# A change to a kernel

A Trainium2 kernel in Tile. Each change is traced through the code before it is run; then its result is given, and at the end why.

## The inputs

From the reference program:

~~~python
D_MODEL = 1024
BATCH = 1
SEQ = 256
DEPTH = 2
N_EVEN = (DEPTH + 1) // 2
N_ODD = DEPTH // 2
D_PLE = 256
EPS = 1e-6
CONV_GROUPS = 8
CONV_GROUP_DIM = 64
CONV_DIM = CONV_GROUPS * CONV_GROUP_DIM
CONV_WIDTH = 3
GMLP_HEADS = 8
GMLP_HEAD_DIM = 64
GMLP_DIM = GMLP_HEADS * GMLP_HEAD_DIM
GMLP_CHUNK = 128
EVEN_IN = 3 * CONV_DIM + 2 * GMLP_DIM
EVEN_MIX = CONV_DIM + GMLP_DIM
MLA_HEADS = 8
MLA_NOPE = 64
MLA_ROPE = 32
MLA_V = 64
MLA_QK = MLA_NOPE + MLA_ROPE
Q_LORA = 384
KV_LORA = 256
ROPE_THETA = 10000.0
ATTN_BLOCK = 128
MLSTM_HEADS = 4
MLSTM_QK = 64
MLSTM_V = 128
MLSTM_CHUNK = 64
ODD_IN = Q_LORA + KV_LORA + MLA_ROPE + 2 * MLSTM_HEADS * MLSTM_QK + 2 * MLSTM_HEADS * MLSTM_V + 2 * MLSTM_HEADS
ODD_MIX = MLA_HEADS * MLA_V + MLSTM_HEADS * MLSTM_V
D_FF = -(-8 * D_MODEL // (3 * 256)) * 256
DEPTH_2 = 1
N_MIXERS = 4
CONV_WIDTH_2 = 31
HGRN_EXPAND = 128
HGRN_HEADS = D_MODEL // HGRN_EXPAND
HGRN_CHUNK = 64
POOL_WINDOWS = (2, 4, 8, 16)
SB_HEADS = 16
def setup_inputs(seed=0):
    out = dict(first_inputs(seed))
    for name, value in second_inputs(seed + 1).items():
        if name != "x":
            out[name + "_2"] = value
    return out
def setup_inputs(seed=0):
    import zlib
    import numpy as np
    out = dict(_drawn_inputs(seed))
    spreads = {}
    factors = {'g_ple': 4.353,
     'ev_g_v': 3.758,
     'od_g_qa': 8.0,
     'od_g_kva': 8.0,
     'od_g_q': 8.0,
     'od_g_k': 8.0,
     'od_g_mh': 4.839,
     'ada_b_2': 5.266,
     'norm_mix_g_2': 8.0,
     'norm_ffn_g_2': 5.127,
     'conv_b_in_2': 8.0,
     'conv_b_dw_2': 8.0,
     'conv_ln_g_2': 8.0,
     'conv_ln_b_2': 8.0,
     'moe_b_rg_2': 8.0,
     'moe_b_re_2': 22.256}
    for name, (base, spread) in spreads.items():
        noise = np.random.default_rng([zlib.crc32(name.encode()), seed]).standard_normal(out[name].shape)
        drawn = base * np.exp(spread * noise) if base else spread * noise
        out[name] = __import__('jax').numpy.asarray(drawn.astype(out[name].dtype))
    for name, factor in factors.items():
        out[name] = (out[name] * factor).astype(out[name].dtype)
    return out
~~~

## The kernel

This version passes the check below. Parts that the changes do not touch are left out, as marked.

~~~python
import math
from contextlib import ExitStack
import concourse.bass as bass
import concourse.tile as tile
from concourse import mybir
from concourse._compat import with_exitstack
F32 = mybir.dt.float32
F32R = mybir.dt.float32r
BF16 = mybir.dt.bfloat16
I32 = mybir.dt.int32
AF = mybir.ActivationFunctionType
ALU = mybir.AluOpType
# ... lines 13 to 23 left out
def kernel_body(ctx, tc, A, out, stop=None):
# ... lines 25 to 28 left out
    small = ctx.enter_context(tc.tile_pool(name="small", bufs=2))
    xp = ctx.enter_context(tc.tile_pool(name="xp", bufs=1))
    ring = ctx.enter_context(tc.tile_pool(name="ring", bufs=4))
    split = ctx.enter_context(tc.tile_pool(name="split", bufs=8, side="right"))
    dram = ctx.enter_context(tc.tile_pool(name="scratch", bufs=1, space=DRAM))
    ps_stack = ExitStack()
    ps = ps_stack.enter_context(tc.tile_pool(name="ps", bufs=1, space=PSUM))
    def psum(tag):
        return ps.tile([128, 512], F32, name=tag, tag=tag, bufs={"mm": 4, "tp": 2, "aux": 2}[tag])
    def act(o, i, f, scale=1.0, bias=0.0, accum_out=None):
        if accum_out is None:
            return S.activation(o, i, f, bias=bias, scale=scale)
        return S.activation(o, i, f, bias=bias, scale=scale, accum_out=accum_out)
    def tt(o, a, b, op, e=None):
        return (e or V).tensor_tensor(o, a, b, op=op)
    def ts(o, a, s1, s2, op0, op1=None, e=None):
        if op1 is None:
            return (e or V).tensor_scalar(o, a, s1, None, op0=op0)
        return (e or V).tensor_scalar(o, a, s1, s2, op0=op0, op1=op1)
    def stt(o, a, s, b, op0, op1, accum_out=None):
        if accum_out is None:
            return V.scalar_tensor_tensor(o, a, s, b, op0=op0, op1=op1)
        return V.scalar_tensor_tensor(o, a, s, b, op0=op0, op1=op1, accum_out=accum_out)
    def red(o, i, op):
        return V.tensor_reduce(o, i, op=op, axis=AX.X)
    MUL, ADD, SUB, MAX, MIN = ALU.mult, ALU.add, ALU.subtract, ALU.max, ALU.min
    BG_EVERY = 12
    count = [0]
    last_due = [0]
    fills = []
    pumping = [False]
    def pump(force=False):
        if pumping[0]:
            return
        pumping[0] = True
        while fills and (force or fills[0][0] <= count[0]):
            fills.pop(0)[1]()
        pumping[0] = False
    def fill(gap, fn):
        due = max(count[0], last_due[0]) + gap
        last_due[0] = due
        fills.append((due, fn))
    def flush():
        pump(force=True)
        last_due[0] = count[0]
    def mm(o, lhsT, rhs, start, stop_):
        T.matmul(o, lhsT, rhs, start=start, stop=stop_)
        if not pumping[0]:
            count[0] += 1
            if background and count[0] >= quiet[0] and count[0] % BG_EVERY == 0:
                background.pop(0)()
            pump()
    def mm3(o, x, w, start, stop_):
        mm(o, x[0], w[0], start, False)
# ... lines 83 to 96 stand in the diff
    background = []
    ada_raw = {}
    ada_steps = []
    def prep(between=None):
        j = at_[0]
        at_[0] += 1
        i, k0, nk = halves[j]
        n = seq[i][1]
        if k0 == 0:
            raws[0] = ring.tile([128, 2048], F32, name="raw", tag="raw")
            pieces = 2 if between else 1
            f = seq[i][0] * n
# ... lines 109 to 115 stand in the diff
        f = nk * n
        src = raws[0][:, k0 * n:k0 * n + f]
        act(hi[:, :f], src, AF.Copy)
        tt(lo[:, :f], src, hi[:, :f].bitcast(F32), SUB)
        for k in range(nk):
            ready[i, k0 + k] = j, hi[:, k * n:(k + 1) * n], lo[:, k * n:(k + 1) * n]
    def need(i, k):
# ... lines 123 to 135 stand in the diff
    xTl = xp.tile([128, 2, 8, 128], F32R, name="xTl", tag="xTl")
    ident = const.tile([128, 128], F32, name="ident")
    G.memset(ident, 1.0)
    G.affine_select(out=ident, in_=ident, pattern=[[1, 128]], compare_op=ALU.is_equal, fill=0.0,
                    base=0, channel_multiplier=-1)
    mhalf = const.tile([128, 32], F32, name="mhalf")
    G.memset(mhalf, -0.5)
    upper = const.tile([128, 128], F32, name="upper")
    G.memset(upper, 1.0)
    G.affine_select(out=upper, in_=upper, pattern=[[1, 128]], compare_op=ALU.is_ge, fill=0.0,
                    base=0, channel_multiplier=-1)
    supper = const.tile([128, 128], F32, name="supper")
    G.memset(supper, 1.0)
    G.affine_select(out=supper, in_=supper, pattern=[[1, 128]], compare_op=ALU.is_gt, fill=0.0,
                    base=0, channel_multiplier=-1)
    cmask = const.tile([128, 256], F32, name="cmask")
    G.memset(cmask, 0.0)
    G.affine_select(out=cmask[:, 128:], in_=cmask[:, 128:], pattern=[[-1, 128]], compare_op=ALU.is_ge,
                    fill=NEG, base=0, channel_multiplier=1)
    ones = const.tile([128, 128], F32, name="ones")
    G.memset(ones, 1.0)
    col, ncol = col_plan()
    vc = const.tile([128, ncol], F32, name="vc")
    S.dma_start(vc, A["cols"])
    pos_i = const.tile([128, 2], I32, name="pos_i")
    S.dma_start(pos_i, A["pos"])
    rowp, nrow = row_plan()
    rows = const.tile([128, nrow], F32, name="rows")
    G.dma_start(rows, row_bcast(A["rows"], nrow))
    def row(name):
        o, n = rowp[name]
        return rows[:, o:o + n]
    ws_stack = ExitStack()
    l0 = ws_stack.enter_context(tc.tile_pool(name="l0", bufs=1))
    wsT = l0.tile([128, 8, 128], F32, name="wsT")
    yTh = l0.tile([128, 2, 8, 128], F32R, name="yTh")
    yTl = l0.tile([128, 2, 8, 128], F32R, name="yTl")
    def t512(name, pool, bufs=2):
        return pool.tile([128, 512], F32, name=name, tag=name, bufs=bufs)
    x0T = {}
    for h in range(2):
        for g in range(2):
            x0T[h, g] = t512("cs" if h == 0 else "bs", l0).rearrange("p (k t) -> p k t", k=4)
    G.dma_start(wsT, A["wsT"])
    gv_row = l0.tile([128, 512], F32, name="gv_row")
    G.dma_start(gv_row, row_bcast(A["g_v"], 512))
    ada_row = dram.tile([1, 6 * D], F32, name="ada_row")
    rstd = [None, None]
    junk = const.tile([128, D], BF16, name="junk")
    def power(o, i, n):
        G.tensor_tensor(o, i, mhalf[:, :n], op=ALU.pow)
    def norm_stat(h, want_half=False):
        ss = small.tile([128, 1], F32, name="ss", tag=f"ss{h}")
        act(junk, X[:, h, :], AF.Square, accum_out=ss)
        ms = small.tile([128, 1], F32, name="ms", tag=f"ms{h}")
        ts(ms, ss, 1.0 / D, EPS, MUL, ADD)
        rs = small.tile([128, 2], F32, name="rs", tag=f"rs{h}")
        power(rs[:, 0:1], ms, 1)
        if want_half:
            tt(rs[:, 1:2], rs[:, 0:1], mhalf[:, 0:1], MUL, e=G)
        rstd[h] = rs
    def affine(dst, src, g, sc, bi=None):
        for i in range(4):
            k = 4 * g + i
            act(dst[:, i, :], src[:, i, :], AF.Identity, scale=sc[:, k:k + 1],
                bias=0.0 if bi is None else bi[:, k:k + 1])
    def x_split(h, g, gcol, src, bi=None):
        xf = small.tile([128, 4, 128], F32, name="xf", tag="xf")
        affine(xf, src, g, vc[:, gcol:gcol + 8] if isinstance(gcol, int) else gcol, bi)
        sl = slice(4 * g, 4 * g + 4)
        V.tensor_copy(xTh[:, h, sl, :], xf)
        tt(xTl[:, h, sl, :], xf, xTh[:, h, sl, :].bitcast(F32), SUB)
    def x_transpose(h, g, gcol):
        tp = psum("tp").rearrange("p (k t) -> p k t", k=4)
        for i in range(4):
            k = 4 * g + i
            T.transpose(tp[:, i, :], X[:, h, k * 128:(k + 1) * 128], ident)
        x_split(h, g, gcol, tp)
    def diag_rstd(h):
        dg = small.tile([128, 128], F32, name="dg", tag=f"dg{h}", bufs=1)
        ts(dg, ident, rstd[h][:, 0:1], None, MUL, e=G)
        return dg
    def x_scaled_t(tp, h, g, dg):
        for i in range(4):
            k = 4 * g + i
            T.matmul(tp[:, i, :], X[:, h, k * 128:(k + 1) * 128], dg, start=True, stop=True)
    QUIET = 30
    def boundary(h, gcol, want_half=False, gap=8):
        quiet[0] = count[0] + QUIET
        last_due[0] = count[0]
        fill(gap, lambda: x_transpose(h, 0, gcol))
        fill(3, lambda: x_transpose(h, 1, gcol))
        fill(2, lambda: norm_stat(h, want_half))
    def xw(h, k):
        return xTh[:, h, k, :], xTl[:, h, k, :]
    def half_chunk(pt, n, h, blocks, x_of=xw, k0s=(0, 4), nks=(4, 4), first=True, last=True):
        for bi, w in enumerate(blocks):
            for kk in range(nks[bi]):
                hi, lo = w(kk)
                mm3(pt[:, :n], x_of(h, k0s[bi] + kk), (hi[:, :n], lo[:, :n]),
                    first and bi == 0 and kk == 0,
# ... lines 237 to 246 stand in the diff
        for bi in range(2):
            b = nxt()
            for h in range(2):
                half_chunk(pts[h], n, h, [b], k0s=(4 * bi,), first=bi == 0, last=bi == 1)
                if bi == 1:
                    evac(h, pts[h][:, :n])
    def split_t(dst_hi, dst_lo, tp):
        act(dst_hi, tp, AF.Copy)
        tt(dst_lo, tp, dst_hi.bitcast(F32), SUB)
    def resid(h, n, pt):
        sl = X[:, h, n * 512:(n + 1) * 512]
        tt(sl, sl, pt, ADD)
    def x0_split(h, g):
        SP.dma_start(x0T[h, g], A["xT"][:, h, 4 * g:4 * g + 4, :])
        gcol = col["g_mix"] + 4 * g
        xf = small.tile([128, 4, 128], F32, name="xf", tag="xf")
        for i in range(4):
            ts(xf[:, i, :], x0T[h, g][:, i, :], vc[:, gcol + i:gcol + i + 1], None, MUL)
        sl = slice(4 * g, 4 * g + 4)
        V.tensor_copy(xTh[:, h, sl, :], xf)
        tt(xTl[:, h, sl, :], xf, xTh[:, h, sl, :].bitcast(F32), SUB)
    x0_split(0, 0)
    prep(True)
    x0_split(1, 0)
    prep()
    x0_split(0, 1)
    x0_split(1, 1)
    prep()
    prep()
    for h in range(2):
        SP.dma_start(X[:, h, :], A["x"][0, h * 128:(h + 1) * 128, :])
    for h in range(2):
        norm_stat(h)
    cact = const.tile([128, 8], F32, name="cact")
    def rope_tables():
        lp = small
        posf = lp.tile([128, 2], F32, name="posf", bufs=1)
        V.tensor_copy(posf, pos_i)
        invf = lp.tile([128, 16], F32, name="invf", bufs=1)
        for j in range(16):
            V.memset(invf[:, j:j + 1], float(bass_f32(10000.0 ** (-2.0 * j / 32))))
        ang = lp.tile([128, 2, 16], F32, name="ang", bufs=1)
        for h in range(2):
            ts(ang[:, h, :], invf, posf[:, h:h + 1], None, MUL)
        for q, shift in enumerate((0.25, 0.0)):
            kk = lp.tile([128, 2, 16], F32, name="kk", bufs=1, tag=f"kk{q}")
            ts(kk, ang, 1.0 / (2 * math.pi), shift, MUL, ADD)
            ts(kk, kk, 12582912.0, -12582912.0, ADD, ADD)
            rr = lp.tile([128, 2, 16], F32, name="rr", bufs=1, tag=f"rr{q}")
            stt(rr, kk, -6.28125, ang, MUL, ADD)
            c2 = float(bass_f32(2 * math.pi - 6.28125, 12))
            stt(rr, kk, -c2, rr, MUL, ADD)
            stt(rr, kk, -(2 * math.pi - 6.28125 - c2), rr, MUL, ADD)
            if q == 0:
                ts(rr, rr, math.pi / 2, None, ADD)
            ts(rr, rr, 3.1415925, -3.1415925, MIN, MAX)
            act(kk, rr, AF.Sin)
            for h in range(2):
                for w_, gn in enumerate((row("gq_pe"), row("gk_pe"))):
                    V_dst = rope[:, h, w_, q]
                    if q == 0:
                        tt(V_dst, gn.rearrange("p (a f) -> p a f", a=2),
                           kk[:, h:h + 1, :].to_broadcast([128, 2, 16]), MUL)
                    else:
                        stt(V_dst[:, 0:1, :], gn[:, 16:32].rearrange("p (a f) -> p a f", a=1), -1.0,
                            kk[:, h:h + 1, :], MUL, MUL)
                        tt(V_dst[:, 1:2, :], gn[:, 0:16].rearrange("p (a f) -> p a f", a=1),
                           kk[:, h:h + 1, :], MUL)
    rope = const.tile([128, 2, 2, 2, 2, 16], F32, name="rope")
    gqk = const.tile([96, 1], F32, name="gqk")
# ... lines 317 to 324 stand in the diff
            background.append(lambda kk=kk: ada_mac(j, 4 * half + kk, rv[:, kk, :]))
    def ada_mac(j, k, w_):
        if k == 0:
            ada_acc[j] = small.tile([128, 512], F32, name="ada_acc", tag="ada_acc", bufs=1)
            ts(ada_acc[j], w_, cact[:, 0:1], None, MUL)
        else:
            stt(ada_acc[j], w_, cact[:, k:k + 1], ada_acc[j], MUL, ADD)
        if k == 7:
            br = small.tile([1, 512], F32, name="ada_b", tag="ada_b", bufs=1)
            G.dma_start(br, A["ada_b"][0:1, 512 * j:512 * (j + 1)])
            background.insert(0, lambda: None)
            background.insert(1, lambda: ada_sum(j, br))
    def ada_sum(j, br):
        pt = psum("aux")
        T.matmul(pt[0:1, :], ones[:, 0:1], ada_acc[j], start=True, stop=True)
        tt(br, pt[0:1, :], br, ADD)
        if j // 2 in (2, 5):
            G.dma_start(ada_row[0:1, 512 * j:512 * (j + 1)], br)
        else:
            background.insert(0, lambda: ada_columns(j, br))
    def ada_columns(j, br):
        pt = psum("aux")
        for i in range(4):
            T.matmul(pt[:, i:i + 1], br[0:1, i * 128:(i + 1) * 128], ones[0:1, 0:1], start=True, stop=True)
        V.tensor_copy(modc[:, 4 * j:4 * j + 4], pt[:, 0:4])
    modc = const.tile([128, 48], F32, name="modc")
    for j in range(12):
        for half in range(2):
            ada_steps.append((j, half))
    mx = l0
    vn = [None, None]
    gu = [None, None]
    cs = [None, None]
    zc = [None, None]
    bs = [None, None]
    zcT = mx.tile([128, 4, 258], F32, name="zcT")
    V.memset(zcT[:, :, 0:2], 0.0)
    cv = mx.tile([128, 4, 256], F32, name="cv")
    def ev_v(h, pt):
        v_ = t512("gv", mx)
        act(v_, pt, AF.Gelu_apprx_tanh, scale=rstd[h][:, 0:1])
        sq = t512("sq", mx, 1)
        tt(sq, v_, v_, MUL)
        st = small.tile([128, 8], F32, name="st8", tag=f"st8{h}")
        red(st, sq.rearrange("p (a d) -> p a d", a=8), ADD)
        ts(st, st, 1.0 / 64, EPS, MUL, ADD)
        r8 = small.tile([128, 8], F32, name="r8", tag=f"r8{h}")
        power(r8, st, 8)
        tt(v_.rearrange("p (a d) -> p a d", a=8), v_.rearrange("p (a d) -> p a d", a=8),
           r8[:, :, None].to_broadcast([128, 8, 64]), MUL)
        vn[h] = v_
    def ev_u(h, pt):
        u_ = t512("gu", mx)
        act(u_, pt, AF.Gelu_apprx_tanh, scale=rstd[h][:, 0:1])
# ... lines 379 to 390 left out
        tt(m_, m_, gu[h], MUL)
        yb[h] = m_
    def y_transpose(h, src, k0):
        t_ = psum("tp").rearrange("p (k t) -> p k t", k=4)
        for i in range(4):
            T.transpose(t_[:, i, :], src[:, i * 128:(i + 1) * 128], ident)
        split_t(yTh[:, h, k0:k0 + 4, :], yTl[:, h, k0:k0 + 4, :], t_)
    def ev_c(h, pt):
        cs[h] = t512("cs", mx)
        act(cs[h], pt, AF.Identity, scale=rstd[h][:, 0:1])
    def ev_x(h, pt):
        zc[h] = cs[h]
        stt(zc[h], pt, rstd[h][:, 0:1], cs[h], MUL, MUL)
        def tr():
            t_ = psum("tp").rearrange("p (k t) -> p k t", k=4)
            for i in range(4):
                T.transpose(t_[:, i, :], zc[h][:, i * 128:(i + 1) * 128], ident)
            act(zcT[:, :, 2 + 128 * h:130 + 128 * h], t_, AF.Copy)
            if h == 1:
                c0 = col["ev_w_conv"]
                for k in range(4):
                    ts(cv[:, k, :], zcT[:, k, 0:256], vc[:, c0 + k:c0 + k + 1], None, MUL)
                    for j in (1, 2):
                        stt(cv[:, k, :], zcT[:, k, j:j + 256], vc[:, c0 + 4 * j + k:c0 + 4 * j + k + 1],
                            cv[:, k, :], MUL, ADD)
        fill(8, tr)
    def ev_b(h, pt):
        bs[h] = t512("bs", mx)
        act(bs[h], pt, AF.Identity, scale=rstd[h][:, 0:1])
        def tr():
            t_ = psum("tp").rearrange("p (k t) -> p k t", k=4)
            for i in range(4):
                T.transpose(t_[:, i, :], bs[h][:, i * 128:(i + 1) * 128], ident)
            ya = cv[:, :, 128 * h:128 * h + 128]
            tt(ya, t_, ya, MUL)
            act(yTh[:, h, 0:4, :], ya, AF.Copy)
            tt(yTl[:, h, 0:4, :], ya, yTh[:, h, 0:4, :].bitcast(F32), SUB)
        fill(6, tr)
    dense(512, ev_v)
    dense(512, ev_u)
    for h in range(2):
        fill(12, lambda h=h: spatial(h))
    for h in range(2):
        fill(12, lambda h=h: y_transpose(h, yb[h], 4))
    dense(512, ev_c)
    dense(512, ev_x)
    dense(512, ev_b)
    def yw(h, k):
        return yTh[:, h, k, :], yTl[:, h, k, :]
    def out_proj(korder, gcol, yw, want_half=False):
        pts = {}
        for n in range(2):
            b = nxt()
# ... lines 444 to 460 stand in the diff
        def a_transpose(h, src, k0, nk):
            t_ = psum("tp").rearrange("p (k t) -> p k t", k=4)
            for i in range(nk):
                T.transpose(t_[:, i, :], src[:, i * 128:(i + 1) * 128], ident)
            split_t(aTh[:, h, k0:k0 + nk, :], aTl[:, h, k0:k0 + nk, :], t_[:, :nk, :])
        def ev_gate(h, pt):
            n = pt.shape[1]
            at[h] = t512("at", ap_, 3)
            act(at[h][:, :n], pt, AF.Silu, scale=rstd[h][:, 0:1])
        def ev_up(j, h, pt):
            n = pt.shape[1]
            a_ = at[h]
            stt(a_[:, :n], pt, rstd[h][:, 0:1], a_[:, :n], MUL, MUL)
            fill(8, lambda: a_transpose(h, a_, 4 * j, n // 128))
        for j in range(FULL):
            if l == 0 and j == 1:
                act(cact, vc[:, col["c"]:col["c"] + 8], AF.Silu)
                rope_tables()
            dense(512, ev_gate, by_half=j == 0)
            dense(512, lambda h, pt, j=j: ev_up(j, h, pt))
        def ev_both(h, pt):
            ev_gate(h, pt[:, 0:256])
            ev_up(FULL, h, pt[:, 256:512])
        dense(512, ev_both)
        pT = ap_.tile([128, 2, 2, 128], F32, name="pT", tag="at", bufs=3)
        SP.dma_start(pT, A["pT"][:, l])
        pTh = ap_.tile([128, 2, 2, 128], F32R, name="pTh", tag="at", bufs=3)
        pTl = ap_.tile([128, 2, 2, 128], F32R, name="pTl", tag="at", bufs=3)
        fill(24, lambda: split_t(pTh, pTl, pT))
        def aw(h, k):
            return aTh[:, h, k, :], aTl[:, h, k, :]
        gcol = col["g_ple"] + 8 * l
        for n in range(2):
            pts = [psum("mm"), psum("mm")]
            for bi in range(4):
                b = nxt()
# ... lines 497 to 512 stand in the diff
            for h in range(2):
                pt = psum("mm")
                for kk in range(2):
# ... lines 516 to 521 stand in the diff
                tg = t512("at", ap_, 3)
                act(tg, pt, AF.Tanh, scale=rstd[h][:, 1:2])
                stt(tg, tg, -1.0, pp[h][:, n * 512:(n + 1) * 512], ADD, MUL)
                sl = X[:, h, n * 512:(n + 1) * 512]
                tt(sl, sl, tg, ADD)
                if n == 1:
                    end(h)
            dense(512, ev_ple, by_half=True)
        fs.close()
    def dump():
        flush()
        for h in range(2):
            SP.dma_start(out[0, h * 128:(h + 1) * 128, :], X[:, h, :])
        ps_stack.close()
    ws_stack.close()
    if stop == "mix0":
        return dump()
    ffn_ple(0, lambda h: boundary(h, col["g_mix"] + 8, want_half=True))
    if stop == "ple0":
        return dump()
    def mixer1():
        mst = ExitStack()
        mp = mst.enter_context(tc.tile_pool(name="l1", bufs=1, reuse_waits="tile"))
        gmh = mp.tile([128, 512], F32, name="gmh")
        G.dma_start(gmh, row_bcast(A["g_mh"], 512))
        def b2(name, shape=(128, 512), dt=F32):
            return mp.tile(list(shape), dt, name=name, tag="b2", bufs=15)
        def b3(name):
            return mp.tile([128, 8, 96], F32, name=name, tag="b3", bufs=4)
        mT = mp.tile([128, 4, 256], F32, name="mT")
        kT = mp.tile([96, 8, 256], F32, name="kT")
        qT = [mp.tile([96, 8, 128], F32, name=f"qT{h}") for h in range(2)]
        gz = small.tile([128, 2, 8], F32, name="gz", bufs=1)
        za, ql, kp, mqk, kn, vv, qs, kk, mv, mo = ([None, None] for _ in range(10))
        rq = [None, None]
        stat = [None, None]
        kvh = b2("kvh", (128, 2, 2, 128), F32R)
        kvl = b2("kvl", (128, 2, 2, 128), F32R)
        qlh = [b2(f"qlh{h}", (128, 3, 128), F32R) for h in range(2)]
        qll = [b2(f"qll{h}", (128, 3, 128), F32R) for h in range(2)]
        def sumsq(o, i, n):
            j_ = small.tile([128, 384], BF16, name="junk1", tag="junk1", bufs=1)
            stt(j_[:, :n], i, 1.0, i, MUL, MUL, accum_out=o)
        def lat_t(h, src, n, gcol, dh, dl):
            t_ = psum("tp").rearrange("p (k t) -> p k t", k=4)
            for i in range(n):
                T.transpose(t_[:, i, :], src[:, i * 128:(i + 1) * 128], ident)
            xf = small.tile([128, 4, 128], F32, name="xf", tag="xf")
            for i in range(n):
                act(xf[:, i, :], t_[:, i, :], AF.Identity, scale=vc[:, gcol + i:gcol + i + 1])
            V.tensor_copy(dh, xf[:, :n, :])
            tt(dl, xf[:, :n, :], dh.bitcast(F32), SUB)
        def ev_a(h, pt):
            za[h] = b2(f"za{h}")
# ... lines 576 to 594 left out
        def ev_b(h, pt):
            ql[h] = b2(f"ql{h}")
# ... lines 597 to 634 left out
        def arow(h):
# ... lines 636 to 639 left out
            if h == 0:
                W[0] = [b2("w0a", (128, 2, 128)), b2("w0b", (128, 2, 128))]
                W[1] = [b2("w1a", (128, 2, 256)), b2("w1b", (128, 2, 256))]
# ... lines 643 to 657 left out
            for i in range(4):
                w_ = W[h][i // 2][:, i % 2, :]
                act(w_, w_, AF.Exp, bias=M_[:, i:i + 1])
        def ev_c(h, pt):
            mqk[h] = b2(f"mqk{h}")
            act(mqk[h], pt, AF.Identity, scale=rstd[h][:, 0:1])
            def tr():
                t_ = psum("tp").rearrange("p (k t) -> p k t", k=4)
                for i in range(4):
                    T.transpose(t_[:, i, :], mqk[h][:, i * 128:(i + 1) * 128], ident)
                act(mT[:, :, h * 128:(h + 1) * 128], t_, AF.Copy)
            fill(8, tr)
        def norm8(src, n, name):
            sq = b2("sq8", (128, 8, n))
            tt(sq, src, src, MUL)
            st = small.tile([128, 8], F32, name="st8", tag="st8" + name)
            red(st, sq, ADD)
            ts(st, st, 1.0 / n, EPS, MUL, ADD)
            r8 = small.tile([128, 8], F32, name="r8", tag="r8" + name)
            power(r8, st, 8)
            return r8[:, :, None].to_broadcast([128, 8, n])
        def head_t(h, src, g, dst, scale=None):
            t_ = psum("tp").rearrange("p (k t) -> p k t", k=4)
            for i in range(4):
                T.transpose(t_[0:96, i, :], src[:, 4 * g + i, :], ident)
            if scale is None:
                act(dst, t_[0:96], AF.Copy)
            else:
                act(dst, t_[0:96], AF.Identity, scale=scale)
        def do_k(h):
            r8 = norm8(kn[h], 64, f"k{h}")
            kk[h] = b3(f"kk{h}")
            tt(kk[h][:, :, 0:64], kn[h], r8, MUL)
            V.tensor_copy(kk[h][:, :, 64:96], kp[h].to_broadcast([128, 8, 32]))
            for g in range(2):
                fill(8 - 4 * g, lambda g=g: head_t(h, kk[h], g, kT[:, 4 * g:4 * g + 4, h * 128:(h + 1) * 128]))
        def do_q(h):
            qn, qp = qs[h][:, :, 0:64], qs[h][:, :, 64:96]
            r8 = norm8(qn, 64, f"q{h}")
            tt(qn, qn, r8, MUL)
            r8 = norm8(qp, 32, f"p{h}")
            tt(qp, qp, r8, MUL)
            qr = b2("qr", (128, 8, 32))
            rope_apply(qr, qp, 0, h, 8)
            V.tensor_copy(qp, qr)
            for g in range(2):
                fill(8 - 4 * g, lambda g=g: head_t(h, qs[h], g, qT[h][:, 4 * g:4 * g + 4, :], gqk))
        def ev_v(h, pt):
            mv[h] = b2(f"mv{h}")
            act(mv[h], pt, AF.Identity, scale=rstd[h][:, 0:1])
        def ev_o(h, pt):
            mo[h] = b2(f"mo{h}")
            act(mo[h], pt, AF.Tanh, scale=rstd[h][:, 1:2])
# ... lines 711 to 717 stand in the diff
                pt = psum("mm")
                for k in range(2):
                    mm3(pt, (kvh[:, h, k, :], kvl[:, h, k, :]),
                        tuple(t_[:, n * 512:(n + 1) * 512] for t_ in b(k)), k == 0, k == 1)
                pv = pt.rearrange("p (a d) -> p a d", a=4)
# ... lines 723 to 729 stand in the diff
                pt = psum("mm")
                half_chunk(pt, 384, h, [b[n]], x_of=lambda h, k: (qlh[h][:, k, :], qll[h][:, k, :]),
                           k0s=(0,), nks=(3,))
# ... lines 733 to 738 stand in the diff
        qk_scale = 96 ** -0.5
        def s1(g):
            h, hd, n = banks[g]
            w_ = 128 * (h + 1)
            pt = psum("aux").rearrange("p (a k) -> p a k", a=n)
            for i in range(n):
                T.matmul(pt[:, i, :], qT[h][:, hd + i, :], kT[:, hd + i, 0:w_], start=True, stop=True)
            P[g] = b2("P", (128, n, w_))
            m_ = cmask[:, 256 - w_:256] if h else cmask[:, 128:256]
            stt(P[g], pt, qk_scale, m_[:, None, :].to_broadcast([128, n, w_]), MUL, ADD)
            mx_ = small.tile([128, 4], F32, name="mx_", tag="mx_")
            red(mx_[:, :n], P[g], MAX)
            ts(mx_[:, :n], mx_[:, :n], -1.0, None, MUL)
            for i in range(n):
                act(P[g][:, i, :], P[g][:, i, :], AF.Exp, bias=mx_[:, i:i + 1],
                    accum_out=rsum[h][:, hd + i:hd + i + 1])
        def s2(g):
            t_ = psum("tp").rearrange("p (k t) -> p k t", k=4)
            pf = P[g].rearrange("p a k -> p (a k)")
            for i in range(4):
                T.transpose(t_[:, i, :], pf[:, i * 128:(i + 1) * 128], ident)
            PT[g] = b2("PT", (128, 4, 128))
            act(PT[g], t_, AF.Copy)
        def s3(g):
            h, hd, n = banks[g]
            if hd == 0:
                pvt[h] = psum("mm")
            nk = h + 1
            for i in range(n):
                for k in range(nk):
                    T.matmul(pvt[h][:, (hd + i) * 64:(hd + i + 1) * 64], PT[g][:, i * nk + k, :],
                             vv[k][:, hd + i, :], start=k == 0, stop=k == nk - 1)
        def s4(h):
            V.reciprocal(rsum[h], rsum[h])
            y_ = b2("yc", (128, 8, 64))
            tt(y_, pvt[h].rearrange("p (a d) -> p a d", a=8), rsum[h][:, :, None].to_broadcast([128, 8, 64]), MUL)
            pvt["y", h] = y_
        def y_tr(h, src, k0):
            t_ = psum("tp").rearrange("p (k t) -> p k t", k=4)
            for i in range(4):
                T.transpose(t_[:, i, :], src[:, i * 128:(i + 1) * 128], ident)
            split_t(xTh[:, h, k0:k0 + 4, :], xTl[:, h, k0:k0 + 4, :], t_)
        mbanks = [(0, 0), (0, 1), (1, 0), (1, 1)]
        den = [small.tile([128, 4], F32, name="den", tag=f"den{h}", bufs=1) for h in range(2)]
        def m1(g):
            h, s_ = mbanks[g]
            w_ = 128 * (h + 1)
            pt = psum("aux")[:, :2 * w_].rearrange("p (a k) -> p a k", a=2)
            for a in range(2):
                T.matmul(pt[:, a, :], mT[64 * s_:64 * s_ + 64, a, h * 128:(h + 1) * 128],
                         mT[64 * s_:64 * s_ + 64, 2 + a, 0:w_], start=True, stop=True)
            wt = W[h][s_]
            stt(wt, pt, 64 ** -0.5, wt, MUL, MUL)
            red(den[h][:, 2 * s_:2 * s_ + 2], wt, ADD)
            sw[g] = wt
        def m2(g):
# ... lines 795 to 800 left out
            swT[g] = b2("swT", (128, n, 128))
# ... lines 802 to 812 left out
        def m4(h):
# ... lines 814 to 819 left out
            hm = b2("hm", (128, 4, 128))
# ... lines 821 to 823 left out
            sq = b2("sqm", (128, 4, 128))
# ... lines 825 to 881 left out
    def preload(n):
        while len(moe_w) < min(n, 6 * NEXP):
# ... lines 884 to 886 left out
            if s_ < 4:
                t_ = ring.tile([128, 2048], F32, name="raw", tag="raw")
# ... lines 889 to 893 left out
            moe_w.append(t_)
# ... lines 895 to 898 left out
    yc = cp.tile([128, 8, 256], F32, name="yc")
    g1row = cp.tile([128, D], F32, name="g1row")
    G.dma_start(g1row, row_bcast(ada_row[0:1, 2 * D:3 * D], D))
    wcv = cu.tile([128, 256], F32, name="wcv")
    G.dma_start(wcv, A["w_conv"])
    wsh = wcv.rearrange("p (m n) -> p m n", m=8)
    onesd = cp.tile([128, 128], F32, name="onesd")
    G.memset(onesd, 1.0 / D)
    mu = psum("aux")
    eye = cu.tile([128, 32], F32, name="eye")
    red(eye, ident.rearrange("p (j c) -> p c j", j=4), ADD)
    UW = 288
    def conv_mm(pt, w, c0, h):
        if h is None:
            o, hs = pt.rearrange("p (h t) -> p h t", h=2), slice(0, 2)
        else:
            o, hs = pt[:, h * 128:(h + 1) * 128], h
        for k in range(8):
            wk = w(k)
            for i, (w_, x_) in enumerate(((0, xTh), (0, xTl), (1, xTh))):
                mm(o, wk[w_][:, c0:c0 + 128], x_[:, hs, k, :], k == 0 and i == 0, k == 7 and i == 2)
    u4, taps, upair = {}, {}, {}
    def conv_taps_w(m):
        taps[m] = cu.tile([128, 32, 32], F32, name="taps", tag="taps", bufs=3)
        tt(taps[m], wsh[:, m, :, None].to_broadcast([128, 32, 32]),
           eye[:, None, :].to_broadcast([128, 32, 32]), MUL, e=G)
    def conv_u(m, pt):
        cb = col["conv_b_in_2"]
        sg = cu.tile([128, 256], F32, name="sg", tag="sg", bufs=2)
        act(sg, pt[:, 256:512], AF.Sigmoid, bias=vc[:, cb + 8 + m:cb + 9 + m])
        q, i = divmod(m, 2)
        if i == 0:
            upair[q] = cu.tile([128, 2, UW], F32, name="u", tag="u", bufs=2)
            G.memset(upair[q][:, :, 0:30], 0.0)
            G.memset(upair[q][:, :, 286:UW], 0.0)
        u = upair[q]
        stt(u[:, i, 30:286], pt[:, 0:256], vc[:, cb + m:cb + m + 1], sg, ADD, MUL)
        if i == 0:
            return
        ud = dram.tile([2, 128, UW], F32, name="ud", tag="ud", bufs=4)
        G.dma_start(ud.rearrange("m c s -> c m s"), u)
        u4[q] = cu.tile([128, 8, 284], F32, name="u4", tag="u4", bufs=2)
        for j in range(4):
            G.dma_start(u4[q][32 * j:32 * j + 32],
                        bass.AP(tensor=ud.tensor, offset=ud.offset + j,
                                ap=[[UW, 32], [32 * UW, 8], [1, 284]]))
    def conv_pe(m):
        pt = psum("mm")
        for i in range(8):
            for g in range(4):
                T.matmul(pt[32 * g:32 * g + 32, 0:256], taps[m][:, 8 * g + i, :],
                         u4[m // 2][:, 4 * (m % 2) + g, 4 * i:4 * i + 256], start=i == 0, stop=i == 7)
        c0 = col["conv_b_dw_2"]
# ... lines 952 to 958 stand in the diff
        if h == 1:
            conv_x(1, 0)
            conv_x(1, 1)
        for m in range(2):
            conv_mm(p01[m], w01[m], 0, h)
# ... lines 964 to 974 stand in the diff
    plan = [("i", 2), ("i", 3), ("c", 0), ("c", 1), ("i", 4), ("m", 0), ("m", 1), ("i", 5), ("c", 2), ("c", 3), ("i", 6),
            ("m", 2), ("m", 3), ("i", 7), ("c", 4), ("c", 5), ("m", 4), ("m", 5), ("c", 6), ("c", 7), ("m", 6), ("m", 7)]
    for what, m in plan:
        if what == "i":
            conv_in_proj(m)
        elif what == "c":
            conv_pe(m)
            if m < 5:
                conv_taps_w(m + 3)
        else:
            conv_mean(m, m == 0, m == 7)
    ustk.close()
    while at_[0] < len(halves):
        prep()
    wring = ctx.enter_context(tc.tile_pool(name="wring", bufs=4, reuse_waits="tile"))
    preload(8)
    ss_c = psum("aux")
    sq = [None, None]
    for q in range(2):
        ms = slice(4 * q, 4 * q + 4)
        tt(yc[:, ms, :], yc[:, ms, :], mu[:, None, 0:256].to_broadcast([128, 4, 256]), SUB)
        sq[q] = cp.tile([128, 4, 256], F32, name="sq", tag="sq", bufs=2)
        act(sq[q], yc[:, ms, :], AF.Square)
    for h in range(2):
        for m in range(8):
            T.matmul(ss_c[:, h:h + 1], sq[m // 4][:, m % 4, h * 128:(h + 1) * 128], ones[:, 0:1],
                     start=m == 0, stop=m == 7)
    lv = small.tile([128, 2], F32, name="lv", bufs=1)
    ts(lv, ss_c[:, 0:2], 1.0 / D, EPS, MUL, ADD)
    lr = small.tile([128, 2], F32, name="lr", bufs=1)
    power(lr, lv, 2)
    rb = psum("tp")
    for h in range(2):
        T.transpose(rb[:, h * 128:(h + 1) * 128], lr[:, h:h + 1].to_broadcast([128, 128]), ident)
    cg, cb = col["conv_ln_g_2"], col["conv_ln_b_2"]
    for m in range(8):
        y = yc[:, m, :]
        tt(y, y, rb[:, 0:256], MUL)
        act(y, y, AF.Silu, scale=vc[:, cg + m:cg + m + 1], bias=vc[:, cb + m:cb + m + 1])
        y2 = y.rearrange("p (h t) -> p h t", h=2)
        act(xTh[:, :, m, :], y2, AF.Copy)
        tt(xTl[:, :, m, :], y2, xTh[:, :, m, :].bitcast(F32), SUB)
    moe_dg = [None, None]
    for n in range(2):
        def ev_co(h, pt, n=n):
            t_ = cp.tile([128, 512], F32, name="co", tag="co", bufs=2)
            tt(t_, pt, g1row[:, n * 512:(n + 1) * 512], MUL)
            resid(h, n, t_)
            if n == 1:
                norm_stat(h)
                moe_dg[h] = diag_rstd(h)
        dense(512, ev_co, by_half=n == 1)
    cstk.close()
    if stop == "conv":
# ... lines 1029 to 1064 left out
    def rtile(name, *shape, pool=rt):
        return pool.tile([128] + list(shape), F32, name=name)
# ... lines 1067 to 1093 left out
    on = rtile("on", 2, 4)
# ... lines 1095 to 1132 left out
    before = rtile("before", 32, pool=moe)
# ... lines 1134 to 1173 left out
    def down(hid, weights, n_e, before=lambda h: None):
# ... lines 1175 to 1182 left out
        py = [pbank("w"), pbank("w")]
# ... lines 1184 to 1283 left out
def weight_plan():
    plan = []
    def cols(name, l, ks, spans):
        for c0, n in spans:
            for k0, nk in ks:
                plan.append((nk, [(name, l, k0, c0, n)]))
    def ffn_ple(l):
# ... lines 1291 to 1293 left out
        for k0, nk in K8:
            plan.append((nk, [("w_gate", l, k0, 512 * FULL, 256), ("w_up", l, k0, 512 * FULL, 256)]))
# ... lines 1296 to 1302 left out
    for k0, nk in K8:
        plan.append((nk, [("od_w_in", 0, k0, 384, 288), ("od_w_in", 0, k0, 2208, 8)]))
# ... lines 1305 to 1311 left out
    for m in range(8):
        plan.append((8, [("conv_w_in_2", 0, 0, 128 * m, 128), ("conv_w_in_2", 0, 0, 1024 + 128 * m, 128)]))
# ... lines 1314 to 1330 left out
def lay_out(I):
# ... lines 1332 to 1354 left out
    return {
# ... lines 1356 to 1364 left out
        "ada": np.asarray(I["ada_w_2"])[0].reshape(2, 4, 128, 12, 512).transpose(3, 0, 2, 1, 4).reshape(24, 128, 2048),
# ... lines 1366 to 1391 left out
~~~

## The check

Each version is built for the chip and then run in the instruction-level simulator with its race detector on. The run must end, and the outputs must be finite and agree with the reference within bounds. A version can fail by a data race, a semaphore race, a deadlock, NaN or inf, wrong values, a read of memory that it has not written, or a refusal by the build. The simulator fills memory that was never written with NaN and refuses most reads of bytes that still belong to an earlier tile. Tile gives a tile its slot at its first write; tiles of one tag take their slots in the order in which the code first writes them, while other ready work may be reordered; a deadlock over slots is found when the kernel is built.

## Change 1, to the kernel above

~~~diff
--- before.py
+++ after.py
@@ -83,14 +83,15 @@
         mm(o, x[0], w[1], False, False)
         mm(o, x[1], w[0], False, stop_)
     seq = [(nk, sum(p_[4] for p_ in parts)) for nk, parts in weight_plan()]
-    ADA_FROM = 20
+    ADA_AT = list(range(24, 52, 2)) + list(range(72, 92, 2))
     halves = []
     first_half = []
     for i, (nk, n) in enumerate(seq):
         first_half.append(len(halves))
         per = {512: 2, 296: 2, 384: 2, 1024: 1, 256: 4}[n]
         halves += [(i, k0, min(per, nk - k0)) for k0 in range(0, nk, per)]
-    AHEAD = 4
+    AHEAD = 7
+    hold = []
     raws, ready = {}, {}
     at_ = [0, 0]
     quiet = [0]
@@ -109,7 +110,7 @@
             for q in range(pieces):
                 c = slice(q * f // pieces, (q + 1) * f // pieces)
                 SP.dma_start(raws[0][:, c], A["dense"][i, :, c])
-            if i >= ADA_FROM and (i - ADA_FROM) * 2 % 7 < 2 and ada_steps:
+            if i in ADA_AT:
                 ada_load(*ada_steps.pop(0))
         hl = split.tile([128, 2, 1024], F32R, name="hl", tag="hl")
         hi, lo = hl[:, 0, :], hl[:, 1, :]
@@ -123,13 +124,14 @@
         while (i, k) not in ready:
             prep()
         j, hi, lo = ready[i, k]
-        if count[0] >= quiet[0]:
-            while at_[0] <= min(j + AHEAD, len(halves) - 1):
-                prep()
+        if count[0] >= quiet[0] and at_[0] <= min(min([j - 1] + hold) + AHEAD, len(halves) - 1):
+            prep()
         return hi, lo
-    def nxt():
+    def nxt(kept=False):
         i = at_[1]
         at_[1] += 1
+        if kept:
+            hold.append(first_half[i])
         return lambda k: need(i, k)
     X = xp.tile([128, 2, D], F32, name="X")
     xTh = xp.tile([128, 2, 8, 128], F32R, name="xTh", tag="xTh")
@@ -237,10 +239,12 @@
                     last and bi == len(blocks) - 1 and kk == nks[bi] - 1)
     def dense(n, evac, by_half=False):
         if by_half:
-            blocks = [nxt(), nxt()]
+            blocks = [nxt(True), nxt(True)]
             for h in range(2):
                 pt = psum("mm")
                 half_chunk(pt, n, h, blocks)
+                if h == 1:
+                    hold.clear()
                 evac(h, pt[:, :n])
             return
         pts = [psum("mm"), psum("mm")]
@@ -317,8 +321,9 @@
     tt(gqk, vc[0:96, col["g_q"]:col["g_q"] + 1], vc[0:96, col["g_k"]:col["g_k"] + 1], MUL)
     tt(wsT, wsT, upper[:, None, :].to_broadcast([128, 8, 128]), MUL)
     ada_acc = {}
+    ada_pool = [None]
     def ada_load(j, half):
-        raw = ring.tile([128, 2048], F32, name="raw", tag="raw")
+        raw = ada_pool[0].tile([128, 2048], F32, name="ada", tag="ada")
         rv = raw.rearrange("p (k n) -> p k n", n=512)
         SP.dma_start(raw, A["ada"][2 * j + half])
         for kk in range(4):
@@ -444,17 +449,19 @@
             for h in range(2):
                 pts[n, h] = psum("mm")
                 half_chunk(pts[n, h], 512, h, [b], x_of=yw, k0s=(korder[0],), nks=(4,), last=False)
-        b2 = [nxt(), nxt()]
+        b2 = [nxt(True), nxt(True)]
         flush()
         for h in range(2):
             for n in range(2):
                 half_chunk(pts[n, h], 512, h, [b2[n]], x_of=yw, k0s=(korder[1],), nks=(4,), first=False)
                 resid(h, n, pts[n, h])
             boundary(h, gcol, want_half)
+        hold.clear()
     out_proj((4, 0), col["g_ffn"], yw)
     def ffn_ple(l, end, mid=None):
         fs = ExitStack()
         ap_ = fs.enter_context(tc.tile_pool(name=f"ffn{l}", bufs=1, reuse_waits="tile"))
+        ada_pool[0] = ap_
         aTh = ap_.tile([128, 2, 22, 128], F32R, name="aTh")
         aTl = ap_.tile([128, 2, 22, 128], F32R, name="aTl", tag="aTl")
         at = {}
@@ -497,16 +504,17 @@
                 for h in range(2):
                     half_chunk(pts[h], 512, h, [b], x_of=aw, k0s=(DOWN_K[bi][0],), nks=(DOWN_K[bi][1],),
                                first=bi == 0, last=False)
-            b2 = [nxt(), nxt()]
+            b2 = [nxt(True), nxt(True)]
             for h in range(2):
                 half_chunk(pts[h], 512, h, b2, x_of=aw, k0s=(DOWN_K[4][0], DOWN_K[5][0]), nks=(4, 4),
                            first=False)
                 resid(h, n, pts[h])
                 if n == 1:
                     boundary(h, gcol, want_half=True)
+            hold.clear()
         ppt = ap_.tile([128, 2, D], F32, name="pp", tag="aTl")
         pp = [ppt[:, h, :] for h in range(2)]
-        b = nxt()
+        b = nxt(True)
         if mid is not None:
             mid()
         for n in range(2):
@@ -516,6 +524,7 @@
                     mm3(pt, (pTh[:, h, kk, :], pTl[:, h, kk, :]),
                         tuple(t_[:, n * 512:(n + 1) * 512] for t_ in b(kk)), kk == 0, kk == 1)
                 act(pp[h][:, n * 512:(n + 1) * 512], pt, AF.Copy, scale=-0.5)
+        hold.clear()
         flush()
         for n in range(2):
             def ev_ple(h, pt, n=n):
@@ -711,7 +720,7 @@
         dense(296, ev_a, by_half=True)
         dense(384, ev_b)
         dense(512, ev_c)
-        b = nxt()
+        b = nxt(True)
         for h in range(2):
             kn[h], vv[h] = b2(f"kn{h}", (128, 8, 64)), b2(f"vv{h}", (128, 8, 64))
             for n in range(2):
@@ -723,7 +732,8 @@
                 act(kn[h][:, 4 * n:4 * n + 4, :], pv[:, :, 0:64], AF.Identity, scale=rq[h][:, 0:1])
                 act(vv[h][:, 4 * n:4 * n + 4, :], pv[:, :, 64:128], AF.Identity, scale=rq[h][:, 0:1])
             do_k(h)
-        b = [nxt(), nxt()]
+        hold.clear()
+        b = [nxt(True), nxt(True)]
         for h in range(2):
             qs[h] = b3(f"qs{h}")
             for n in range(2):
@@ -733,6 +743,7 @@
                 act(qs[h][:, 4 * n:4 * n + 4, :], pt[:, :384].rearrange("p (a d) -> p a d", a=4),
                     AF.Identity, scale=rq[h][:, 2:3])
             do_q(h)
+        hold.clear()
         rsum = [small.tile([128, 8], F32, name="rsum", tag=f"rsum{h}", bufs=1) for h in range(2)]
         banks = [(0, 0, 4), (0, 4, 4), (1, 0, 2), (1, 2, 2), (1, 4, 2), (1, 6, 2)]
         P, PT, pvt, sw, swT = {}, {}, {}, {}, {}
@@ -952,7 +963,7 @@
         act(yc[:, m, :], pt[:, 0:256], AF.Identity, bias=vc[:, c0 + m:c0 + m + 1])
     def conv_mean(m, first, last):
         T.matmul(mu[:, 0:256], onesd, yc[:, m, :], start=first, stop=last)
-    w01 = [nxt(), nxt()]
+    w01 = [nxt(True), nxt(True)]
     p01 = [psum("mm"), psum("mm")]
     for h in range(2):
         flush()
@@ -964,11 +975,13 @@
             conv_mm(p01[m][:, 256:512], w01[m], 128, h)
             if h == 1:
                 conv_u(m, p01[m])
+    hold.clear()
     def conv_in_proj(m):
-        w = nxt()
+        w = nxt(True)
         pt = psum("mm")
         conv_mm(pt[:, 0:256], w, 0, None)
         conv_mm(pt[:, 256:512], w, 128, None)
+        hold.clear()
         conv_u(m, pt)
     for m in range(3):
         conv_taps_w(m)
~~~

### Trace

1. The hunks in order.
   - `ADA_AT` replaces the stride rule: 14 blocks, 24 to 50, then 10 blocks, 72 to 90.
   - `AHEAD` becomes 7 and `hold` is new.
   - `prep` loads ada at `i in ADA_AT`.
   - After its forced `while`, `need` preps at most one half, bounded by `min([j - 1] + hold) + AHEAD`.
   - `nxt(kept)` appends to `hold`.
   - `dense(by_half)`, `out_proj`, the down projection, the ple block, the mixer1 kv and q blocks, `w01` and `conv_in_proj` hold and clear.
   - `ada_load` moves from `ring` tag "raw" (4 slots) to `ada_pool[0]` tag "ada". `ada_pool[0] = ap_`, a `bufs=1` pool closed by `fs.close()`.

2. Can a split slot be retaken while its half is still needed? `split` has 8 slots, so half q takes the slot of q-8. The opportunistic bound is q = j-1+7 = j+6, which takes j-2.
   - In plain `dense`, one block is used for h=0 and then again for h=1. For 512, nk=4 and per=2 give two halves, j0 and j0+1.
   - At j0+1 with h=0, q reaches j0+7 and takes j0-1. Half j0 stays for h=1, so this is safe.
   - The 384 blocks (nk 3 or 4), the 296 blocks, the 1024 blocks (nk 2, per 1) and the 256 blocks (nk 8, per 4) also have two halves.

3. Held blocks. With two blocks from f, `hold` contains f and f+2, and the bound f+7 takes the slot of f-1. Halves f to f+3 survive until the clear. The forced `while (i, k) not in ready: prep()` ignores `hold`, but it only goes up to the wanted half f+3, whose slot was f-5. The clear in `dense` comes after the last `half_chunk` of h=1, and the one in `conv_in_proj` after both `conv_mm`. Slots of "hl" are sound.

4. Raw ring. `raws[0]` belongs to one block and its halves are prepped in sequence. Four slots without the ada tiles leave more room than before. Nothing is lost here.

5. Block numbers, needed for `ada_pool`. Layer 0 has five `dense(512)` of 2 blocks: 0 to 9. `out_proj` takes 10 to 13.
   - ffn0: D_FF = 2816, so five full columns of 4 blocks (14 to 33), `ev_both` (34, 35), 12 down blocks (36 to 47), ple 48, and `ev_ple` (49 to 52).
   - Mixer1 takes 53 to 69 with its own `out_proj`, by the printed `dense` calls and outputs. So ffn1 starts at 70.

6. Is the pool set and open at each load? Block 24 can be prepped from about block 21 on. That is inside ffn0 and after `act(cact, ...)`, traced at j == 1 (block 18). Block 50 is needed before `fs.close()`. Could block 72 be prepped in mixer1 under a closed pool? Blocks 68 and 69 are held, so the bound is f68+7, the second half of 71. Block 72 therefore comes after `ada_pool[0] = ap_` of ffn1. The writes land in an open pool.

7. Are the readers traced before that pool closes? Each `ada_load` appends four `ada_mac`, popped only by `count[0] % BG_EVERY == 0` with `count[0] >= quiet[0]`, one per 12 `mm`.
   - Demand of the 14 loads: 56 macs. Seven values of j reach k == 7, each inserting an empty step and `ada_sum`: 14 more. `ada_columns` runs for j = 0, 1, 2, 3, 6: 5 more. The total is 75 pops.

8. Supply from block 21 to the close. A 512 block is 4 x 2 x 3 = 24 `mm`.
   - Blocks 21 to 35: 360.
   - Down: 22 x 2 x 3 = 132 per n, 264 in all. The last 24 (n=1, h=1) fall in the 30 of `QUIET`.
   - Block 48: 24, all quiet, since `boundary(1)` has just set `quiet`.
   - `ev_ple`: 96. The first 6 are quiet, and the last 24 are quiet after `end(0)`.
   - Usable: 360 + 240 + 66 = 666, which is about 55 pops.

9. So about 20 of the 75 background steps are untraced at `fs.close()`. The first pair shows the trend: two loads span four blocks, 96 `mm` or 8 pops, against 11 steps. `flush()` does not help: it runs `fills`, not `background`. All of `ffn_ple` is printed and it drains nothing before `fs.close()`.

10. What does that mean for the slot? "ada" has one slot. With a backlog of k loads, the next load's `SP.dma_start(raw, ...)` is traced before the macs of earlier ada tiles. Its first write must await those later `stt` on VectorE. The macs need only `cact`, `ada_acc` and their own tile. So inside the pool this is a delay.

11. At the close it is worse. Several ada tiles, among them the last ones, have readers traced in mixer1, while pool `l1` opens over the space of `ffn0`. Tiles of `l1` on the bytes of the ada slot can then need bytes whose release depends on macs traced after them. Those macs sit on VectorE among work that reads `l1` tiles. The loads themselves form a chain through one slot: load, four macs, next load.

12. Does a real cycle follow? `ada_acc` (one slot) needs `ada_sum`, which takes an `aux` PSUM tile in traced order. Mixer1 also uses `aux` in `s1` and `m1`, which read `kT`, `qT` and `mT` of `l1`. About 20 pops after roughly 30 quiet `mm` reach some 250 `mm` into mixer1, near the q block and `dense` v. Where `s1` is issued is left out, so whether an ada sum falls behind it is open. The last mac is about 17 pops in, so the cycle by `aux` alone is not certain.

13. The second batch. Ten loads from 72 to 90 need about 55 pops, and blocks 70 to 108 supply more than that, so any leftover there is small. Values are otherwise unchanged: `ada_steps` keeps its order and 24 entries, and each j sums k = 0 to 7.

14. Weighing. Split slots, raw slots and pool opening hold. The one fault is the backlog: tiles of a closed one-slot pool still have unread data, and their space goes to `l1`. Since a release waits on every accessor, the likeliest failure is a wait over slots that cannot be met, found at the build. A read of overwritten bytes is second. A scheduler that moves all leftover macs early would let it pass, so certainty is limited.

Verdict before the run: it deadlocks (chance of passing: 36 in 100).

### Result

The version deadlocked.

~~~text
DeadlockException: Deadlock detected!
Tile ada_b_1796 (needed by I-1797, InstDMACopy from kernel.py::339) is waiting for a slot of tag 'ada_b' (without tag= or offset=, a tile's tag is its name) of pool 'small' (bufs=1); all of that tag's slots are held by ada_b_1566.
Tile ada_1417 (needed by I-1418, InstDMACopy from kernel.py::328) is waiting for a slot of tag 'ada' (without tag= or offset=, a tile's tag is its name) of pool 'ffn0' (bufs=1); all of that tag's slots are held by ada_1322.
If the tiles on a line above must be live at the same time, raise bufs= for their tag or give some of them another tag.
  line 1401, in kernel: with tile.TileContext(nc) as tc:
~~~

## Trying a fix

The message says that `ada_1417` waits for the one "ada" slot of `ffn0`, held by `ada_1322`, and `ada_b_1796` for the slot of `ada_b_1566`. Loads come every two blocks, 48 `mm` or 4 pops, but a pair costs 8 macs, an empty step, a sum and mostly columns: 11 pops. Macs of `ada_1322` therefore likely trail the load of `ada_1417`. Later raw loads queue behind that load on SP, and their splits likely stand before those macs on VectorE: a cycle. Without `ada_1417`, the sum and columns that free `ada_b_1566` cannot run. The move from four "raw" slots to one set this off. A repair can trace every reader before the slot's next write, and before `fs.close()`; more slots would only postpone the growing backlog.

~~~diff
--- before.py
+++ after.py
@@ -324,4 +324,6 @@
     ada_pool = [None]
     def ada_load(j, half):
+        while background:
+            background.pop(0)()
         raw = ada_pool[0].tile([128, 2048], F32, name="ada", tag="ada")
         rv = raw.rearrange("p (k n) -> p k n", n=512)
@@ -537,4 +539,6 @@
                     end(h)
             dense(512, ev_ple, by_half=True)
+        while background:
+            background.pop(0)()
         fs.close()
     def dump():
~~~

Each load now follows all four macs of the load before it, and the sum and columns that free `ada_b` and `ada_acc`, so every slot wait points backwards. No ada reader outlives its pool. The order of the sums is unchanged. The drained steps use "aux" banks between the matmuls of open groups, as single pops did. Left-out users of `background` or a second fault in the held-block bounds remain the risk, which weighs less than the cure. Chance of passing: 80 in 100.

The patched version passed the check.

The run confirms that tracing the queued steps before each load and before `fs.close()` removes the deadlock; it was not made on a chip. The patch cures the fault. It gives up the pacing only for steps still queued at a load or at the close: these are traced at once, and an empty step among them no longer spaces `ada_sum`. The drain at `fs.close()` was not tested alone. "more slots would only postpone" goes too far: the batches are finite, 14 and 10 loads. The SP and VectorE order was a guess: the message names the slots and their holders, not what kept the macs of `ada_1322` from moving ahead. "The move from four "raw" slots to one set this off" tells only half: the change also brought the loads closer together, and no run separates the two.

## Why change 1 failed

The rule that decides the case is that a tile's slot is released only when all its accessors are done. Here the accessors are steps in a paced queue, so the tracing order of the next load against them matters.

Before the change, ada used `ring` with `bufs=4`, and its loads started about 3.5 blocks apart: 84 `mm`, or 7 pops, against at most 5.5 steps asked per load on average. Over blocks of 24 `mm` outside the quiet spans, the queue kept up.

On a chip. The build stops while the instructions are being ordered, so no program exists and nothing reaches a chip.

The trace in hindsight. The verdict was right, but it was reached partly by a wrong cause. Steps 7 to 9 decided it: 75 pops asked against about 55 supplied, and 11 against 8 per pair of loads; these recount correctly.

Step 10 is false: "So inside the pool this is a delay." The message shows the stuck ada tiles inside `ffn0`. Step 14 finds the backlog but names the wrong effect of it: "tiles of a closed one-slot pool still have unread data, and their space goes to `l1`". The message names a slot of `ffn0`, not space taken by `l1`. The patched version drains both before each load and before the close, so its run does not judge the hazard at the close.

Step 12 rested on left-out lines; its `aux` doubt is not what the message reports.

To carry over. When loads into a one-slot tag have readers deferred to a paced queue, count the queued steps per load against the pops between loads. Then check that each reader is traced before the load that retakes its slot. A reader traced later is safe only if nothing that it depends on or is ordered behind waits for that load.
